# Layer-0 mixer schedule: attention head norms as separate steps, earlier gates and clear, direct SiLU on half of Q, later weight splits

A Trainium2 kernel in raw Bass, reviewed for correctness before it was run.

## The reference

~~~python
import math
import jax, jax.numpy as jnp
from jax import lax
import numpy as np
D_MODEL = 1024
BATCH = 1
SEQ = 512
DEPTH = 2
N_EVEN = (DEPTH + 1) // 2
N_ODD = DEPTH // 2
MIX_WIDTH = D_MODEL
EPS = 1e-6
HG_DIM = 128
HG_WIDTH = MIX_WIDTH // 2
HG_HEADS = HG_WIDTH // HG_DIM
DA_HEAD_DIM = 64
DA_V_DIM = 2 * DA_HEAD_DIM
DA_WIDTH = MIX_WIDTH - HG_WIDTH
DA_HEADS = DA_WIDTH // DA_V_DIM
DA_QK_WIDTH = DA_HEADS * 2 * DA_HEAD_DIM
Q_BLOCK = 128
GLA_HEADS = 4
GLA_DK = MIX_WIDTH // 2 // GLA_HEADS
GLA_DV = MIX_WIDTH // GLA_HEADS
GLA_GATE_RANK = 16
GLA_TAU = 16.0
CHUNK = 64
N_GROUPS = 4
EXPERTS_PER_GROUP = 4
N_EXPERTS = N_GROUPS * EXPERTS_PER_GROUP
TOP_K = 2
D_EXPERT = D_MODEL // 2
EVEN_SIZES = (HG_WIDTH, HG_WIDTH, HG_WIDTH, HG_WIDTH, DA_QK_WIDTH, DA_QK_WIDTH, DA_WIDTH)
EVEN_IN = 3584
ODD_SIZES = (GLA_HEADS * GLA_DK, GLA_HEADS * GLA_DK, GLA_HEADS * GLA_DV, MIX_WIDTH, GLA_GATE_RANK)
ODD_IN = 3088
kernel_name = 'hybrid_hgrn2_diffattn_gla_hmoe'
def rms_norm(x, w):
    xf = x.astype(jnp.float32)
    y = xf * lax.rsqrt(jnp.mean(xf * xf, axis=-1, keepdims=True) + EPS)
    return (y * w.astype(jnp.float32)).astype(x.dtype)
def split_cols(p, sizes):
    idx = np.cumsum(sizes)[:-1].tolist()
    return jnp.split(p, idx, axis=-1)
def split_heads(a, n_heads):
    b, t, _ = a.shape
    return a.reshape(b, t, n_heads, -1).transpose(0, 2, 1, 3)
def merge_heads(a):
    b, h, t, d = a.shape
    return a.transpose(0, 2, 1, 3).reshape(b, t, h * d)
def chunk_gated_linear_attention(q, k, v, log_f):
    b, h, t, dk = q.shape
    dv = v.shape[-1]
    n = t // CHUNK
    def to_chunks(a):
        return jnp.moveaxis(a.reshape(b, h, n, CHUNK, a.shape[-1]), 2, 0)
    qc, kc, vc, gc = (to_chunks(a.astype(jnp.float32)) for a in (q, k, v, log_f))
    causal = jnp.tril(jnp.ones((CHUNK, CHUNK), dtype=bool))
    def step(state, inp):
        qi, ki, vi, gi = inp
        cum = jnp.cumsum(gi, axis=-2)
        rel = cum[..., :, None, :] - cum[..., None, :, :]
        decay = jnp.exp(jnp.where(causal[:, :, None], rel, -jnp.inf))
        scores = jnp.sum(qi[..., :, None, :] * ki[..., None, :, :] * decay, axis=-1)
        o_intra = jnp.einsum('bhij,bhjv->bhiv', scores, vi)
        o_inter = jnp.einsum('bhid,bhdv->bhiv', qi * jnp.exp(cum), state)
        last = cum[..., -1:, :]
        k_dec = ki * jnp.exp(last - cum)
        new_state = jnp.exp(last[..., 0, :])[..., None] * state + jnp.einsum('bhjd,bhjv->bhdv', k_dec, vi)
        return new_state, o_intra + o_inter
    s0 = jnp.zeros((b, h, dk, dv), jnp.float32)
    _, o = lax.scan(step, s0, (qc, kc, vc, gc))
    o = jnp.moveaxis(o, 0, 2).reshape(b, h, t, dv)
    return o.astype(v.dtype)
def differential_attention(q1, q2, k1, k2, v, lam):
    scale = DA_HEAD_DIM ** -0.5
    t = q1.shape[2]
    outs = []
    for blk in range(t // Q_BLOCK):
        s, e = blk * Q_BLOCK, (blk + 1) * Q_BLOCK
        mask = jnp.arange(e)[None, :] <= jnp.arange(s, e)[:, None]
        def probs(q, k):
            sc = jnp.einsum('bhqd,bhkd->bhqk', q[:, :, s:e], k[:, :, :e]).astype(jnp.float32) * scale
            return jax.nn.softmax(jnp.where(mask, sc, -jnp.inf), axis=-1)
        w = probs(q1, k1) - lam * probs(q2, k2)
        outs.append(jnp.einsum('bhqk,bhkv->bhqv', w.astype(v.dtype), v[:, :, :e]))
    return jnp.concatenate(outs, axis=2)
def hgrn2_diff_mixer(h, w_in, w_out, lb, hg_o_norm, q_norm, k_norm, lam_vecs, subln, lam_init):
    b, t, _ = h.shape
    hg_q, hg_f, hg_i, hg_g, da_q, da_k, da_v = split_cols(h @ w_in, EVEN_SIZES)
    lb_h = lb.reshape(HG_HEADS, 1, HG_DIM)
    fl = split_heads(hg_f, HG_HEADS).astype(jnp.float32)
    log_f = jnp.log(lb_h + (1.0 - lb_h) * jax.nn.sigmoid(fl))
    key_in = (1.0 - lb_h) * jax.nn.sigmoid(-fl)
    q_hg = jax.nn.silu(split_heads(hg_q, HG_HEADS)) * (HG_DIM ** -0.5)
    o_hg = chunk_gated_linear_attention(q_hg, key_in, split_heads(hg_i, HG_HEADS), log_f)
    o_a = merge_heads(rms_norm(o_hg, hg_o_norm)) * jax.nn.silu(hg_g)
    dq = rms_norm(da_q.reshape(b, t, DA_HEADS, 2, DA_HEAD_DIM), q_norm)
    dk = rms_norm(da_k.reshape(b, t, DA_HEADS, 2, DA_HEAD_DIM), k_norm)
    q1, q2 = dq[..., 0, :].transpose(0, 2, 1, 3), dq[..., 1, :].transpose(0, 2, 1, 3)
    k1, k2 = dk[..., 0, :].transpose(0, 2, 1, 3), dk[..., 1, :].transpose(0, 2, 1, 3)
    lv = lam_vecs.astype(jnp.float32)
    lam = jnp.exp(jnp.sum(lv[0] * lv[1])) - jnp.exp(jnp.sum(lv[2] * lv[3])) + lam_init
    o_da = differential_attention(q1, q2, k1, k2, split_heads(da_v, DA_HEADS), lam)
    o_b = merge_heads(rms_norm(o_da, subln)) * (1.0 - lam_init)
    return jnp.concatenate([o_a, o_b], axis=-1) @ w_out
def gla_mixer(h, w_in, w_alpha, b_alpha, o_norm, w_out):
    q, k, v, g, a = split_cols(h @ w_in, ODD_SIZES)
    log_alpha = jax.nn.log_sigmoid((a @ w_alpha).astype(jnp.float32) + b_alpha.astype(jnp.float32)) / GLA_TAU
    o = chunk_gated_linear_attention(split_heads(q, GLA_HEADS) * (GLA_DK ** -0.5), split_heads(k, GLA_HEADS),
                                     split_heads(v, GLA_HEADS), split_heads(log_alpha, GLA_HEADS))
    o = merge_heads(rms_norm(o, o_norm)) * jax.nn.silu(g)
    return o @ w_out
def hierarchical_moe(h, w_group, b_group, w_router, b_router, w_gate, w_up, w_down):
    b, t, d = h.shape
    hf = h.reshape(b * t, d)
    grp_p = jax.nn.softmax((hf @ w_group).astype(jnp.float32) + b_group.astype(jnp.float32), axis=-1)
    g_sel = jnp.argmax(grp_p, axis=-1)
    g_w = jnp.take_along_axis(grp_p, g_sel[:, None], axis=-1)
    logits_all = jnp.einsum('nd,gde->nge', hf, w_router).astype(jnp.float32) + b_router.astype(jnp.float32)
    exp_logits = jnp.take_along_axis(logits_all, g_sel[:, None, None], axis=1)[:, 0]
    top_p, top_i = lax.top_k(jax.nn.softmax(exp_logits, axis=-1), TOP_K)
    weights = g_w * top_p / jnp.sum(top_p, axis=-1, keepdims=True)
    expert_id = g_sel[:, None] * EXPERTS_PER_GROUP + top_i
    combine = jnp.sum(jax.nn.one_hot(expert_id, N_EXPERTS, dtype=jnp.float32) * weights[..., None], axis=1)
    combine = combine.astype(h.dtype)
    y = jnp.zeros_like(hf)
    for e in range(N_EXPERTS):
        act = jax.nn.silu(hf @ w_gate[e]) * (hf @ w_up[e])
        y = y + combine[:, e:e + 1] * (act @ w_down[e])
    return y.reshape(b, t, d)
def setup_inputs(seed: int = 0) -> dict:
    key = jax.random.key(seed)
    ks = jax.random.split(key, 24)
    def nrm(k, shape, scale):
        return jax.random.normal(k, shape, jnp.float32) * scale
    out_scale = (2 * DEPTH) ** -0.5
    dsc = D_MODEL ** -0.5
    return {
        'x': nrm(ks[0], (BATCH, SEQ, D_MODEL), 1.0),
        'attn_norm': 1.0 + nrm(ks[1], (DEPTH, D_MODEL), 0.02),
        'ffn_norm': 1.0 + nrm(ks[2], (DEPTH, D_MODEL), 0.02),
        'even_w_in': nrm(ks[3], (N_EVEN, D_MODEL, EVEN_IN), dsc),
        'even_w_out': nrm(ks[4], (N_EVEN, MIX_WIDTH, D_MODEL), MIX_WIDTH ** -0.5 * out_scale),
        'hg_lb_logits': nrm(ks[5], (N_EVEN, HG_WIDTH), 0.5),
        'hg_o_norm': 1.0 + nrm(ks[6], (N_EVEN, HG_DIM), 0.02),
        'da_q_norm': 1.0 + nrm(ks[7], (N_EVEN, DA_HEAD_DIM), 0.02),
        'da_k_norm': 1.0 + nrm(ks[8], (N_EVEN, DA_HEAD_DIM), 0.02),
        'da_lambda': nrm(ks[9], (N_EVEN, 4, DA_HEAD_DIM), 0.1),
        'da_subln': 1.0 + nrm(ks[10], (N_EVEN, DA_V_DIM), 0.02),
        'odd_w_in': nrm(ks[11], (N_ODD, D_MODEL, ODD_IN), dsc),
        'gla_w_alpha': nrm(ks[12], (N_ODD, GLA_GATE_RANK, GLA_HEADS * GLA_DK), GLA_GATE_RANK ** -0.5),
        'gla_b_alpha': nrm(ks[13], (N_ODD, GLA_HEADS * GLA_DK), 0.1),
        'gla_o_norm': 1.0 + nrm(ks[14], (N_ODD, GLA_DV), 0.02),
        'odd_w_out': nrm(ks[15], (N_ODD, MIX_WIDTH, D_MODEL), MIX_WIDTH ** -0.5 * out_scale),
        'moe_w_group': nrm(ks[16], (DEPTH, D_MODEL, N_GROUPS), dsc),
        'moe_b_group': nrm(ks[17], (DEPTH, N_GROUPS), 0.01),
        'moe_w_router': nrm(ks[18], (DEPTH, N_GROUPS, D_MODEL, EXPERTS_PER_GROUP), dsc),
        'moe_b_router': nrm(ks[19], (DEPTH, N_GROUPS, EXPERTS_PER_GROUP), 0.01),
        'moe_w_gate': nrm(ks[20], (DEPTH, N_EXPERTS, D_MODEL, D_EXPERT), dsc),
        'moe_w_up': nrm(ks[21], (DEPTH, N_EXPERTS, D_MODEL, D_EXPERT), dsc),
        'moe_w_down': nrm(ks[22], (DEPTH, N_EXPERTS, D_EXPERT, D_MODEL), D_EXPERT ** -0.5 * out_scale),
    }
def reference(x, attn_norm, ffn_norm, even_w_in, even_w_out, hg_lb_logits, hg_o_norm, da_q_norm, da_k_norm,
              da_lambda, da_subln, odd_w_in, gla_w_alpha, gla_b_alpha, gla_o_norm, odd_w_out,
              moe_w_group, moe_b_group, moe_w_router, moe_b_router, moe_w_gate, moe_w_up, moe_w_down):
    lb_sm = jax.nn.softmax(hg_lb_logits.astype(jnp.float32), axis=0)
    lb_all = jnp.cumsum(lb_sm, axis=0) - lb_sm[0:1]
    for layer in range(DEPTH):
        j = layer // 2
        h = rms_norm(x, attn_norm[layer])
        if layer % 2 == 0:
            lam_init = 0.8 - 0.6 * math.exp(-0.3 * layer)
            mix = hgrn2_diff_mixer(h, even_w_in[j], even_w_out[j], lb_all[j], hg_o_norm[j], da_q_norm[j],
                                   da_k_norm[j], da_lambda[j], da_subln[j], lam_init)
        else:
            mix = gla_mixer(h, odd_w_in[j], gla_w_alpha[j], gla_b_alpha[j], gla_o_norm[j], odd_w_out[j])
        x = x + mix
        h = rms_norm(x, ffn_norm[layer])
        x = x + hierarchical_moe(h, moe_w_group[layer], moe_b_group[layer], moe_w_router[layer],
                                 moe_b_router[layer], moe_w_gate[layer], moe_w_up[layer], moe_w_down[layer])
    return x
_drawn_inputs = setup_inputs
def setup_inputs(seed=0):
    import zlib
    import numpy as np
    out = dict(_drawn_inputs(seed))
    spreads = {}
    factors = {'ffn_norm': 3.005,
     'hg_o_norm': 5.322,
     'da_q_norm': 6.65,
     'da_k_norm': 6.897,
     'da_lambda': 6.163,
     'da_subln': 4.738,
     'gla_b_alpha': 3.956,
     'gla_o_norm': 7.126,
     'moe_b_group': 7.994,
     'moe_b_router': 7.217}
    for name, (base, spread) in spreads.items():
        noise = np.random.default_rng([zlib.crc32(name.encode()), seed]).standard_normal(out[name].shape)
        drawn = base * np.exp(spread * noise) if base else spread * noise
        out[name] = __import__('jax').numpy.asarray(drawn.astype(out[name].dtype))
    for name, factor in factors.items():
        out[name] = (out[name] * factor).astype(out[name].dtype)
    return out
~~~

## The kernel before

This version passed the check below.

Parts that the change does not touch are left out, as marked.

~~~python
from contextlib import ExitStack
import concourse.bass as bass
from concourse import mybir
F32 = mybir.dt.float32
F32R = mybir.dt.float32r
I32 = mybir.dt.int32
U8 = mybir.dt.uint8
ALU = mybir.AluOpType
ACT = mybir.ActivationFunctionType
AX = mybir.AxisListType.X
P = 128
EPS = 1e-6
NEG = -1e30
class PsumBanks:
    def __init__(self, full, free):
        self.full, self.free = full, free
        self.count = [0] * 8
        self.last = [None] * 8
        self.uses = {}
    def plan(self, key, banks):
        s = banks[0]
        before = sorted({self.last[b] for b in banks if self.last[b] is not None})
# ... lines 23 to 61 left out
def build(nc, t):
    x_in = t["x"]
    B, T, D = x_in.shape
    NT = T // P
    KD = D // P
    NL = t["attn_norm"].shape[0]
    HW = t["hg_lb_logits"].shape[1]
    NH = 4
    DK = P
    DVS = (t["hg_o_norm"].shape[1], t["gla_o_norm"].shape[1])
    DA_D = t["da_q_norm"].shape[1]
    RANK = t["gla_w_alpha"].shape[1]
    NG, EPG = t["moe_w_group"].shape[2], t["moe_w_router"].shape[3]
    NE = NG * EPG
    NR = NG + NE
    DE = t["moe_w_gate"].shape[3]
    CAP = 96
    NX = (2 * T - 1) // CAP
    NB = NE + NX
    NBC = 32
    NEVER = (NE - 1) * CAP
    FULLS = T // CAP
    GC = 512
    LAM0 = 0.2
    QSCALE = float(DK) ** -0.5
    DASCALE = float(DA_D) ** -0.5
    GATE_SCALE = 1.0 / 16.0
    LEVELS = 7
    assert NG == EPG
    assert (B, NT, KD, NL, HW, DE, NH * DVS[1]) == (1, 4, 8, 2, 512, 512, D) and NB <= NBC
    EVEN = [("dv", 6), ("dq", 4), ("dk", 5), ("f", 1), ("q", 0), ("v", 2), ("g", 3)]
    ODD = [("v", 2), ("q", 0), ("k", 1), ("v2", 3), ("g", 4), ("g2", 5)]
    MIX = [EVEN, ODD]
    first_group = [0, len(EVEN) + 2]
    def mixer_steps(l):
        units = [("proj", l, k, u) for k, _ in MIX[l] for u in range(4)]
        halves = {u: [("half", *u[1:]), u] for u in units}
        levels = []
        for e in range(LEVELS + 1):
            for p in range(2):
                levels.append(([("put", l, e - 1, p), ("upd", l, e, p)] if e else []) + [("mm", l, e, p)])
        last = [(k, l, e, p) for p in range(2) for k, e in (("put", LEVELS), ("upd", LEVELS + 1))]
        steps = []
        if l == 0:
            da = [("da", l, i) for i in range(NT * NH + 3)]
            mid = units[4:20]
            for n, unit in enumerate(mid):
                before = mid[n - 1] if n else unit
                stats, dT, fk = [], [], []
                if n and before[2] in ("dq", "dk"):
                    stats, dT = [(k, *before[1:]) for k in ("sum", "stage")], [("dT", *before[1:])]
                elif unit[2] == "q":
                    fk = ([("gates", l)] if unit[3] == 0 else []) + [("fk", l, unit[3])]
                if n < 6:
                    steps += stats + (halves[unit] if unit[3] == NT - 1 else [unit]) + dT
                else:
                    steps += (stats[:1] + [halves[unit][0], da[2 * (n - 6)]] + stats[1:] + fk + [unit] + dT
                              + da[2 * n - 11:2 * n - 10])
            steps += [("silu", l), ("cum", l)]
            fill = [h for u in units[20:] for h in halves[u]]
            weighted = [("gw", *u[1:]) for u in units[24:]]
            steps += levels[0] + levels[1]
            for n in range(2, 16):
                if n % 4:
                    steps.append(fill.pop(0))
                steps += levels[n]
            dS = [("dS", l, i) for i in range(NT - 1)]
            out = [("out", l, i) for i in range(NT)]
            steps += [fill.pop(0)] + last + [fill.pop(0), ("inter", l), fill.pop(0)] + weighted[0:2]
            steps += [dS[0], dS[1], out[0], fill.pop(0), ("norm", l, 0), dS[2], out[1], fill.pop(0)] + weighted[2:4]
        else:
            steps += ([("alpha", l)] + units[4:6] + [("alpha2", l), units[6]] + halves[units[7]] + [units[8], ("fx", l)]
                      + units[9:11] + halves[units[11]] + [("cum", l)])
            rest = units[12:]
            def weighted(n):
                return [("gw", *rest[n][1:])] if rest[n][2] in ("g", "g2") else []
            for n, unit in enumerate(rest):
                if n < 8:
                    steps += levels[2 * n] + halves[unit][:1] + (weighted(n - 1) if n else []) + levels[2 * n + 1] + [unit]
                elif n == 8:
                    steps += weighted(n - 1) + halves[unit][:1] + last + [unit]
                elif n == 9:
                    steps += [unit] + weighted(n - 1) + [("inter", l)]
                elif n == 10:
                    steps += [halves[unit][0], ("dS", l, 0), unit] + weighted(n - 1) + [("dS", l, 1)]
                else:
                    steps += ([halves[unit][0], ("dS", l, 2), ("out", l, 0), unit] + weighted(n - 1)
                              + [("norm", l, 0), ("out", l, 1)] + weighted(n))
        out, norm, oT, wo = ([(*k, i) for i in range(NT)] for k in (("out", l), ("norm", l), ("oT", l), ("wo", l, 0)))
        half = [("wo half", l, 0, i) for i in range(NT)]
        steps += [oT[0], out[2], norm[1], half[0], norm[2], oT[1], out[3], wo[0], norm[3], half[1], oT[2], wo[1],
                  half[2], oT[3], wo[2], wo[3]]
        n = 2 * l + 1
        hs, xTs, routes = ([(*k, i) for i in range(NT)] for k in (("h", n), ("xT", l), ("route", l)))
        wo = [("wo", l, 1, i) for i in range(NT)]
        steps += [("first", l, 0), wo[0], wo[1], hs[0], xTs[0], wo[2], hs[1], xTs[1], routes[0], ("wo half", l, 1, 3),
                  hs[2], xTs[2], routes[1], wo[3], routes[2], xTs[3], hs[3], routes[3], ("first", l, 1)]
        return steps
    def norm_steps(n):
        u = [("proj", n // 2, MIX[n // 2][0][0], i) for i in range(NT)]
        halves = [("half", *k[1:]) for k in u]
        x, stat, h, hT = ([(kind, n, i) for i in range(NT)] for kind in ("x", "stat", "h", "hT"))
        own = [("split", n // 2, 0, q) for q in range(4)]
        if n == 0:
            return [stat[0], stat[1], h[0], own[0], hT[0], *own[1:], h[1], halves[0], hT[1], stat[2], h[2], u[0], hT[2], stat[3],
                    h[3], u[1], hT[3], u[2], halves[3], u[3]]
        p = [("p", n, i) for i in range(NT)]
        return [x[0], x[1], p[0], own[0], stat[0], h[0], p[1], own[1], hT[0], own[2], own[3], stat[1], halves[0], h[1],
                x[2], p[2], hT[1], stat[2], u[0], h[2], x[3], p[3], hT[2], stat[3], u[1], h[3], hT[3], u[2],
                halves[3], u[3]]
    sums = [[("x", 0), ("x", 1), ("p", 0), ("p", 1), ("x", 2), ("p", 2), ("x", 3), ("p", 3)],
            [("x", 0), ("x", 1), ("x", 2), ("p", 0), ("p", 1), ("x", 3), ("p", 2), ("p", 3)]]
    def x_count(l, kind, i):
        if kind == "wo":
            return 4 * NT * l + i + 1
        upto = sums[l][:sums[l].index((kind, i)) + 1]
        return 4 * NT * l + NT + sum(2 if k == "x" else 1 for k, _ in upto)
    def with_splits(l, steps):
        names = [k for k, _ in MIX[l]]
        out = []
        def next_group(s):
            g = names.index(s[2]) if s[0] == "proj" else len(names) + s[2]
            return [("split", l, g + 1, q) for q in range(4)] if g < len(names) + 1 else [()] * 4
        for s in steps:
            unit = s[0] in ("proj", "wo")
            if unit and s[3] >= NT - 2:
                q = 2 * (s[3] - NT + 2)
                out += [k for k in next_group(s)[q:q + 2] if k]
            out.append(s)
        return out
    STEPS = [with_splits(l, norm_steps(2 * l) + mixer_steps(l)) for l in range(NL)]
    NBK = [NH * dv // GC for dv in DVS]
    ctx = ExitStack()
    with ctx:
        base = nc.sbuf_base
        base += -base % 64
        cursor = [base]
        def at(name, shape, dt, offset):
            return nc.alloc_sbuf_tensor_at(name, shape, dt, offset=offset)
        def size_of(shape, dt):
            n = 1 if dt == U8 else 4
            for s in shape[1:]:
                n *= s
            return n + (-n % 64)
        def sb(name, shape, dt=F32):
# ... lines 207 to 209 left out
        def sem(name):
            return ctx.enter_context(nc.semaphore(name))
        x = sb("x_sb", [P, NT, D])
        KB = 1024
        ring = cursor[0]
        cursor[0] += 56 * KB
        raw = [at(f"group_w{j}", [P, KD, GC], F32, ring + 16 * KB * j) for j in range(2)]
        raw_lo = [at(f"group_low{j}", [P, KD, GC], F32R, ring + 16 * KB * j) for j in range(2)]
        PIECES = 6
        g_hi = at("group_high", [P, PIECES, 2, GC], F32R, ring + 32 * KB)
        etmp = sb("exp_tmp", [P, 2, GC])
        ident = sb("ident", [P, P])
        masks = sb("level_masks", [P, LEVELS + 1, P], U8)
# ... lines 223 to 233 left out
        lb = sb("lower_bound", [P, 4 * NH])
        onw = sb("o_norm_w", [P, DVS[1]])
        subw = sb("subln_w", [P, DVS[0]])
        dqw = sb("da_q_w", [P, 1])
        dkw = sb("da_k_w", [P, 1])
        lamv = sb("lambda_vecs", [P, 4 * DA_D])
        lam = sb("lambda", [P, 4])
        balpha = sb("b_alpha", [P, NH])
        walpha = sb("w_alpha", [P, NH * DK])
# ... lines 243 to 255 left out
        sm = sb("score_sum", [P, 2, 2])
        rs = sb("score_rec", [P, NT * NH, 2])
        r0sq = sb("score_rec_sq", [P, NH])
        eid = sb("eid", [P, 16], I32)
# ... lines 260 to 265 left out
        Q, K, C = ar("Q", 48, [P, NH, T]), ar("K", 56, [P, NH, T]), ar("C", 64, [P, NH, T])
        keT = ar("keT", 64, [P, NT - 1, NH * P])
        G = ar("G", 72, [P, NT, D])
# ... lines 269 to 274 left out
        AT = ar("AT", 96, [P, NT, NH, P])
        S = [[ar(f"S{l}_{i}", kb, [P, NH, DVS[l]]) for i, kb in enumerate(kbs)]
             for l, kbs in enumerate(((104, 106, 108), (104, 108, 88)))]
        QE = Q[:].rearrange("p h n -> p (h n)")
# ... lines 279 to 282 left out
        def wgtT(par):
            return G[:, par, 0:GC]
        def stag(par):
            return G[:, 2 + par, 0:GC]
        xg = ar("xg", 16, [P, D])
        xgTh, xgTl = ar("xgT_high", 20, [P, 2, KD, CAP], F32R), ar("xgT_low", 26, [P, 2, KD, CAP], F32R)
        xgT = ar("xgT", 20, [P, KD, CAP])
        whi = ar("weight_high", 64, [P, 2, KD, GC], F32R)
        yg = [at(f"yg{k}", [P, D], F32, o) for k, o in enumerate(
            [arena + (48 + 4 * k) * KB for k in range(4)] + [ring + 48 * KB, ring + 52 * KB, arena + 68 * KB, arena + 72 * KB])]
# ... lines 293 to 306 left out
        for name, shape in dict(
            L=[NT, NR], ge=[NT * (NG + 1), NG, NG], dif=[NT * (NG + 1), NG, NG], cnt=[NT * (NG + 1), NG],
# ... lines 309 to 322 left out
        PS = ctx.enter_context(nc.psum_tensor("PS", [P, 8, GC], F32))
        hbuf = [nc.dram_tensor(f"h_rows{l}", (T, D), F32).ap() for l in range(NL)]
        ybuf = [nc.dram_tensor(f"y_rows{l}", (NB * CAP, D), F32).ap() for l in range(NL)]
# ... lines 326 to 465 left out
        SPLITS = 4
        KS = KD // SPLITS
        GATE, DOWN, UP, LAST = 2, 3, 4, 3 * NE - 1
# ... lines 469 to 475 left out
        LOWS = 3 * SPLITS - 1
# ... lines 477 to 614 left out
        def _(pool):
# ... lines 616 to 648 left out
            def gather_outputs(l, rows):
                for k in range(2 * NT):
                    i, c = divmod(k, 2)
                    if k == 5:
                        bk.wait_full(pool, ("actT", l), NE - 1)
                    pool.indirect_dma_start(yg[k][:], None, ybuf[l][0:rows], bass.IndirectOffsetOnAxis(
                        slot[:, c, i:i + 1], 0)).then_inc(yg_sem[k], 16)
            for l in range(NL):
                for s in STEPS[l]:
                    if s == ("dT", 0, "dq", 0):
                        store_zeros()
                    if s[0] == "h":
                        power(xrs[:, s[2]:s[2] + 1])
                    elif s[0] == "sum":
                        power(dstd[:, s[3] % 2])
                    elif s[0] == "norm" or s[0] == "da" and s[2] >= 3 and (s[2] - 3) % NH == NH - 1:
                        power(rstd[:, 0:NH])
                pool.wait_ge(idx_ready, l + 1)
                pool.wait_ge(h_stored, 16 * NT * (l + 1))
                pool.sem_inc(gather_issued, 1)
                pool.indirect_dma_start(xg[0:CAP, :], None, hbuf[l][:], bass.IndirectOffsetOnAxis(idx[:, 1:2], 0)
                                        ).then_inc(gathered, 16)
                def next_rows(b):
                    bk.wait_full(pool, ("xgT", l), b - 1)
                    gather(l, b, idxcol_ready, b + (l * (NE - 2) - 1), gathered)
                def up_low(b, par):
                    w, hi, lo = parts(l, UP, par, SPLITS - 1)
                    pool.wait_ge(w_hi, b * (3 * SPLITS) + high_count(l, UP, SPLITS - 1))
                    pool.tensor_tensor(lo, w, hi.bitcast(F32), ALU.subtract).then_inc(w_lo_pool, 1)
                next_rows(2)
                next_rows(3)
# ... lines 680 to 702 left out
        def _(sc):
# ... lines 704 to 717 left out
            def row_stat(n, i):
# ... lines 719 to 722 left out
                sc.wait_ge(sq_done, NT * n + i + 1)
            def head_norm(key, dv, copy=None):
                nbk = NH * dv // GC
                z = PS[:, bk.uses[key][0]:bk.uses[key][0] + nbk, :]
                bk.wait_full(sc, key)
                take_etmp()
                if copy is not None:
                    link(act_(copy.unsqueeze(1), z, ACT.Copy))
                    link(act_(etmp[:, 0:nbk], z, ACT.Square))
                    sc.sem_inc(e_ready, 1)
# ... lines 733 to 736 left out
            for l in range(NL):
                def high(p0, b=0, par=0, which=range(SPLITS)):
                    wait_loaded(sc, l, p0, b, par)
                    for part in which:
                        w, hi, _ = parts(l, p0, par, part)
                        act_(hi, w, ACT.Copy).then_inc(w_hi, 1)
                for s in STEPS[l]:
                    kind = s[0]
                    if kind == "first":
                        if s[2] == 0:
                            bk.wait_full(sc, ("oT", l, NT - 1, 1))
# ... lines 748 to 750 left out
                    elif kind == "split":
# ... lines 752 to 761 left out
                        if g and q >= 2:
                            sc.wait_ge(piece_done, 2 * (g - 1) + q - 1)
                        act_(hi, w, ACT.Copy).then_inc(g_hi_ready, 1)
                    elif kind == "alpha":
                        sc.wait_ge(par2, 16 * 3)
                        act_(wah[:], wa[:], ACT.Copy).then_inc(wa_ready, 1)
                    elif kind == "stat":
                        _, n, i = s
# ... lines 770 to 774 left out
                    elif kind in ("hT", "oT", "xT"):
                        i = s[2]
                        cols = slice(i * P, (i + 1) * P)
                        if in_parts(s):
                            for g in range(2):
                                bk.wait_full(sc, (*s, g))
                                act_(hTh[:, 4 * g:4 * g + 4, cols], bank((*s, g)).rearrange("p (k n) -> p k n", k=4),
                                     ACT.Copy).then_inc(hTh_ready, 1)
                        else:
                            key = (*s, 0)
                            bk.wait_full(sc, key)
                            link(act_(xT[:, 0:4, cols], bank(key).rearrange("p (k n) -> p k n", k=4), ACT.Copy))
                            sc.sem_inc(hT_a, 1)
                            sc.sem_inc(bk.freed(key), 1)
                    elif kind == "alpha2":
                        param(onw[:], t["gla_o_norm"].broadcast_to([P, DVS[1]]), on_loaded)
                        sc.wait_ge(z_ready, NH)
                        link(act_(zab[:, 1], zab[:, 1], ACT.Exp, scale=-1.0))
                        act_(zab[:, 1], zab[:, 1], ACT.Ln, bias=1.0).then_inc(ln_ready, 1)
                    elif kind == "fx":
                        sc.wait_ge(ln_ready, 2)
                        act_(C[:], C[:], ACT.Exp, scale=GATE_SCALE).then_inc(f_ready, 1)
                    elif kind == "proj":
                        _, _, what, u = s
                        bk.wait_full(sc, s)
                        z = bank(s)
                        if what in ("dq", "dk"):
                            take_etmp()
                            act_(etmp[:, 0], z, ACT.Square).then_inc(e_ready, 1)
                        else:
                            if what == "f":
                                sc.wait_ge(zero_stored, 16 * NL)
                                link(act_(C[:, u], z, ACT.Copy))
                            elif what == "q" and l == 0:
                                link(act_(Q[:, u], z, ACT.Copy))
                            elif what in ("g", "g2"):
                                c0 = GC if what == "g2" else 0
                                link(act_(G[:, u, c0:c0 + GC], z, ACT.Silu))
                            elif what == "v":
                                link(act_(h[:, u, 0:GC], z, ACT.Copy))
                            elif what in ("v2", "dv"):
                                link(act_(h[:, u, GC:D], z, ACT.Copy))
                            else:
                                dst, scale = (Q, 1.0) if what == "q" else (K, QSCALE)
                                link(act_(dst[:, u], z, ACT.Copy, scale=scale))
                            sc.sem_inc(QKV_a, 1)
                            sc.sem_inc(bk.freed(s), 1)
                    elif kind == "gates":
                        act_(K[:], C[:], ACT.Sigmoid, scale=-1.0).then_inc(gates_ready, 1)
                        sc.wait_ge(gates_ready, 1)
                        act_(C[:], C[:], ACT.Sigmoid).then_inc(gates_ready, 1)
                    elif kind == "silu":
                        for p in range(2):
                            act_(Q[:, 2 * p:2 * p + 2], Q[:, 2 * p:2 * p + 2], ACT.Silu).then_inc(silu_ready, 1)
                    elif kind == "dT":
                        what, u = s[2:]
                        bk.wait_full(sc, s)
                        dst, w = (dqT, dqw) if what == "dq" else (dkT, dkw)
                        link(act_(dst[:, :, u * P:(u + 1) * P], bank(s).rearrange("p (h n) -> p h n", h=NH),
                             ACT.Copy, scale=w[:, 0:1]))
                        sc.sem_inc(daT, 1)
                        sc.sem_inc(bk.freed(s), 1)
                    elif kind == "inter":
                        for i in range(NT - 1):
                            key = (*s, i)
                            bk.wait_full(sc, key)
                            link(act_(keT[:, i], bank(key), ACT.Copy))
                            sc.sem_inc(keT_ready, 1)
                            sc.sem_inc(bk.freed(key), 1)
                    elif kind == "norm":
                        head_norm(("out", *s[1:]), DVS[l])
                    elif kind == "wo" and s[2] == 1:
                        i = s[3]
                        sc.wait_ge(x_new, x_count(l, "wo", i))
                        row_stat(2 * l + 1, i)
                    elif kind == "da":
                        i = s[2]
                        if i == 0:
# ... lines 853 to 855 left out
                        if 0 <= j < NT * NH:
                            n = (j // NH + 1) * P
                            key = ("wT", j)
                            bk.wait_full(sc, key)
                            link(act_(wgtT(j % 2)[:, 0:n], bank(key)[:, 0:n], ACT.Copy))
                            sc.sem_inc(wT_ready, 1)
                            sc.sem_inc(bk.freed(key), 1)
# ... lines 863 to 874 left out
                        if i >= 0 and i % NH == NH - 1:
                            head_norm(("pv", i // NH), DVS[0], G[:, i // NH, GC:D])
                sc.wait_ge(r_gl, l + 1)
                act_(rt["eg"][:], rt["eg"][:], ACT.Exp).then_inc(r_eg, 1)
                sc.wait_ge(r_x2, l + 1)
                act_(rt["e2"][:], rt["e2"][:], ACT.Exp).then_inc(r_e2, 1)
                def rows_T(b, par):
                    key = ("xgT", l)
                    bk.wait_full(sc, key, b)
                    act_(xgTh[:, par].rearrange("p (g k) n -> p g (k n)", g=2), PS[:, 4:6, 0:4 * CAP], ACT.Copy).then_inc(xgTh_ready, 1)
                def silu(b):
                    bk.wait_full(sc, ("gate", l), b)
                    if l or not isinstance(b, int) or b:
                        sc.wait_ge(act_ready, b + l * NE)
                    link(act_(ex[0:CAP], bank(("gate", l))[0:CAP], ACT.Silu))
                    sc.sem_inc(ex_ready, 1)
                    sc.sem_inc(bk.freed(("gate", l)), 1)
                def block_act(b, par):
# ... lines 893 to 898 left out
                    bk.wait_full(sc, key, b)
                    act_(actTh[:].rearrange("p k n -> p (k n)"), bank(key)[:, 0:4 * CAP], ACT.Copy
                         ).then_inc(actTh_ready, 1)
                    if not last:
                        silu(b + 1)
                        high(UP, b, par)
                    if not (is_int and b >= NE - 2):
# ... lines 906 to 909 left out
                    if last:
                        bk.wait_full(sc, key, b)
                        for c in range(2):
                            link(act_(y_last[0:CAP, c * GC:(c + 1) * GC], PS[0:CAP, 2 + c], ACT.Copy))
                            sc.sem_inc(y_ready, 1)
                        sc.sem_inc(bk.freed(key), 1)
                        return
                    if l or not is_int or b:
                        sc.wait_ge(y_stored, b * 16 + 16 * l * (NE - 1))
                    bk.wait_full(sc, key, b)
                    link(act_(yb[0:CAP].rearrange("p (c n) -> p c n", c=2), PS[0:CAP, 2:4], ACT.Copy))
                    sc.sem_inc(bk.freed(key), 1)
                    sc.dma_start(ybuf[l][bass.ds(b * CAP, CAP), :], yb[0:CAP, :]).then_inc(y_stored, 16)
                    if is_int and b == NE - 2:
                        high(LAST)
                rows_T(0, 0)
                silu(0)
                high(GATE, which=range(0, 2))
                rows_T(1, 1)
# ... lines 929 to 936 left out
                with sc.If(more > 0):
                    sc.wait_ge(y_stored, 16 * (NE - 1) * (l + 1))
                    with sc.Fori(0, NX) as b:
# ... lines 940 to 944 left out
                        sc.wait_ge(ov_pe[l], b * 4 + 3)
                        act_(ex[0:CAP], PS[0:CAP, 0, :], ACT.Silu).then_inc(ov_act[l], 1)
                        sc.wait_ge(ov_pe[l], b * 4 + 4)
                        act_(actT[:].rearrange("p k n -> p (k n)"), PS[:, 6, 0:4 * CAP], ACT.Copy
# ... lines 949 to 958 left out
        def _(pe):
            pe.wait_ge(consts, 11)
            n_st = 0
            def three(out, pairs, first, final):
                (ah, al), (bh, bl) = pairs
                pe.matmul(out, ah, bh, start=first, stop=False)
# ... lines 965 to 977 left out
            for l in range(NL):
# ... lines 979 to 981 left out
                for s in STEPS[l]:
# ... lines 983 to 1075 left out
                    elif kind == "dS":
                        i = s[2]
                        dv = DVS[l]
                        if i == 0:
                            pe.wait_ge(QKV_a, max(v for k, v in qkv_no.items() if k[1] == l and k[2] in ("v", "v2")))
                        pe.wait_ge(keT_ready, (NT - 1) * l + i + 1)
                        bk.acquire(pe, s)
# ... lines 1083 to 1104 left out
                    elif kind == "da":
# ... lines 1106 to 1108 left out
                        if i == 0:
                            pe.wait_ge(QKV_a, qkv_no[("proj", 0, "dv", 3)])
                        if i < NT * NH:
                            ti, c = divmod(i, NH)
# ... lines 1113 to 1181 left out
                M = rt["M"]
# ... lines 1183 to 1310 left out
        def _(ve):
# ... lines 1312 to 1318 left out
            def rsqrt(dst, sums, n):
                roots[0] += 1
                ts(dst, sums, 1.0 / n, EPS, ALU.mult, ALU.add).then_inc(mean_ready, 1)
                ve.wait_ge(root_ready, roots[0])
            def head_norm(z, dv, outer, dst, factor=None):
                if factor is not None:
                    link(tt(r0sq[:], factor, factor, ALU.mult))
# ... lines 1326 to 1385 left out
            for l in range(NL):
# ... lines 1387 to 1391 left out
                for s in STEPS[l]:
                    kind = s[0]
                    if kind == "h":
# ... lines 1395 to 1401 left out
                        stt(h[:, i], x[:, i], xrs[:, i:i + 1], normw[:], ALU.mult, ALU.mult).then_inc(h_ready, 1)
                    elif kind == "first" and s[2] == 0:
                        first_low(0, range(SPLITS))
                        ve.wait_ge(rw_loaded, 16 * (NG + 4) * (l + 1))
# ... lines 1406 to 1454 left out
                    elif kind == "gw":
                        _, _, what, u = s
                        if what == "g" and u == 0:
                            ve.wait_ge(on_loaded, 16 * (l + 1))
                        ve.wait_ge(QKV_a, qkv_no[("proj", *s[1:])])
                        c0 = GC if what == "g2" else 0
                        dv = DVS[l]
                        gd = G[:, u, c0:c0 + GC].rearrange("p (h n) -> p h n", n=dv)
                        link(tt(gd, gd, onw[:, 0:dv].unsqueeze(1).broadcast_to([P, GC // dv, dv]), ALU.mult))
                    elif kind == "sum":
                        u = s[3]
# ... lines 1466 to 1470 left out
                    elif kind == "stage":
                        _, _, what, u = s
                        key = ("proj", *s[1:])
                        n_st[0] += 1
                        ve.wait_ge(root_ready, stage_root(what, u))
                        if n_st[0] > 2:
                            prev = ("dT", 0, "dq" if n_st[0] - 3 < NT else "dk", (n_st[0] - 3) % NT)
                            bk.wait_full(ve, prev)
                        link(tt(stag(u % 2).rearrange("p (g n) -> p g n", n=DA_D),
                                bank(key).rearrange("p (g n) -> p g n", n=DA_D),
                                dstd[:, u % 2].unsqueeze(2).broadcast_to([P, 8, DA_D]), ALU.mult))
                        ve.sem_inc(st_ready, 1)
                        ve.sem_inc(bk.freed(key), 1)
                    elif kind == "cum":
                        if l == 0:
                            ve.wait_ge(silu_ready, 2)
                        else:
                            ve.wait_ge(QKV_a, qkv_no[("proj", l, "k", NH - 1)])
                        ve.sem_inc(X_ready, 1)
                        if l == 1:
                            ve.wait_ge(f_ready, 1)
                        link(ve.memset(AT[:], 0.0))
                    elif kind == "fk":
                        c = s[2]
                        ve.wait_ge(gates_ready, 2)
                        ts(K[:, c], K[:, c], lb[:, 3 * NH + c:3 * NH + c + 1], None, ALU.mult)
                        link(ts(C[:, c], C[:, c], lb[:, 2 * NH + c:2 * NH + c + 1], lb[:, NH + c:NH + c + 1],
                                ALU.mult, ALU.add))
                    elif kind == "upd":
                        _, _, e, p = s
                        for c in (2 * p, 2 * p + 1):
                            bk.wait_full(ve, ("mm", l, e - 1, p, c))
                        hs = slice(2 * p, 2 * p + 2)
                        if e == 1:
                            tt(Q[:, hs], Q[:, hs], C[:, hs], ALU.mult).then_inc(X_ready, 1)
                        else:
                            half = 1 << (e - 2)
                            Qv, Kv = (a[:, hs].rearrange("p h (m c j) -> p (h m) c j", c=2, j=half) for a in (Q, K))
                            G_s = decays[e - 2][:, hs].rearrange("p h (m c) -> p (h m) c", c=2)
                            shape = [P, NH * T // (4 * half), half]
                            tt(Qv[:, :, 1], Qv[:, :, 1], G_s[:, :, 0:1].broadcast_to(shape), ALU.mult)
                            tt(Kv[:, :, 0], Kv[:, :, 0], G_s[:, :, 1:2].broadcast_to(shape), ALU.mult).then_inc(X_ready, 1)
                            link(tt(decays[e - 1][:, hs].rearrange("p h m -> p (h m)"), G_s[:, :, 0], G_s[:, :, 1], ALU.mult))
                    elif kind == "put":
                        _, _, e, p = s
                        for c in (2 * p, 2 * p + 1):
                            key = ("mm", *s[1:], c)
                            bk.wait_full(ve, key)
                            if e == 0:
                                m = masks[:, LEVELS].unsqueeze(1).broadcast_to([P, NT, P])
                                link(ve.copy_predicated(AT[:, :, c], m, bank(key).rearrange("p (i n) -> p i n", i=NT)))
                            else:
                                half = 1 << (e - 1)
                                a = AT[:, :, c].rearrange("p i (m two j) -> p i m two j", two=2, j=half)[:, :, :, 1]
                                m = odd_half(masks[:, e - 1], e).unsqueeze(1).broadcast_to([P, NT, P // (2 * half), half])
                                z = bank(key)[:, 0:T // 2].rearrange("p (i m j) -> p i m j", i=NT, j=half)
                                link(ve.copy_predicated(a, m, z))
                            ve.sem_inc(bk.freed(key), 1)
                            ve.sem_inc(put_done, 1)
                    elif kind == "dS":
                        i = s[2]
                        dv = DVS[l]
                        bk.wait_full(ve, s)
                        for c in range(NH):
# ... lines 1535 to 1541 left out
                        ve.sem_inc(bk.freed(s), 1)
                    elif kind == "norm":
                        i = s[2]
                        dv = DVS[l]
                        s = ("out", *s[1:])
                        head_norm(wide(s, dv), dv, lambda c: G[:, i, c * dv:(c + 1) * dv], G[:, i, 0:NH * dv])
                        ve.sem_inc(bk.freed(s), 1)
                    elif kind == "da":
# ... lines 1550 to 1556 left out
                            key = ("score", i)
                            bk.wait_full(ve, key)
                            s0 = bk.uses[key][0]
                            diag = PS[:, s0:s0 + 2, n - P:n]
                            link(tt(diag, diag, negmask[:].unsqueeze(1).broadcast_to([P, 2, P]), ALU.add))
                            link(red(mx[:, i % 2], PS[:, s0:s0 + 2, 0:n], AX, ALU.max))
                            ts(nb[:, i % 2], mx[:, i % 2], -DASCALE, None, ALU.mult).then_inc(nb_ready, 1)
                        i -= 1
                        if 0 <= i < NT * NH:
                            n = (i // NH + 1) * P
                            ve.wait_ge(p_ready, i + 1)
                            link(ve.reciprocal(rs[:, i], sm[:, i % 2]))
                            link(stt(rs[:, i, 1:2], rs[:, i, 1:2], lam[:, 3:4], sm[:, i % 2, 0:1], ALU.mult, ALU.mult))
                            p0, p1 = (prob[:, i % 2, c, 0:n] for c in range(2))
                            stt(p0, p1, rs[:, i, 1:2], p0, ALU.mult, ALU.add).then_inc(wgt_ready, 1)
                        i -= 2
                        if i >= 0 and i % NH == NH - 1:
                            ti = i // NH
                            head_norm(G[:, ti, GC:D], DVS[0], lambda c: subw[:], G[:, ti, GC:D], rs[:, ti * NH:(ti + 1) * NH, 0])
                    elif kind == "wo":
                        _, _, c, i = s
                        bk.wait_full(ve, s)
                        xs = x[:, i, c * GC:(c + 1) * GC]
                        link(tt(xs, bank(s), xs, ALU.add))
                        ve.sem_inc(bk.freed(s), 1)
                        if c == 1:
                            ve.sem_inc(x_new, 1)
                r = {k: v[:] for k, v in rt.items()}
                key = ("route", l)
                bk.wait_full(ve, key)
                link(tt(r["L"], bank(key)[:, 0:NT * NR].rearrange("p (i n) -> p i n", n=NR),
                        xrs[:].unsqueeze(2).broadcast_to([P, NT, NR]), ALU.mult))
                ve.sem_inc(bk.freed(key), 1)
                link(tt(r["L"], r["L"], rb[:].unsqueeze(1).broadcast_to([P, NT, NR]), ALU.add))
# ... lines 1591 to 1646 left out
                def times_up(b):
                    ve.wait_ge(ex_ready, b + (l * NE + 1))
                    if l or not isinstance(b, int) or b:
                        s_, n_, _ = bk.uses[("actT", l)]
                        ve.wait_ge(bk.full[s_], b + (n_ - 1))
# ... lines 1652 to 1755 left out
_INS = ['x', 'attn_norm', 'ffn_norm', 'even_w_in', 'even_w_out', 'hg_lb_logits', 'hg_o_norm', 'da_q_norm',
        'da_k_norm', 'da_lambda', 'da_subln', 'odd_w_in', 'gla_w_alpha', 'gla_b_alpha', 'gla_o_norm', 'odd_w_out',
        'moe_w_group', 'moe_b_group', 'moe_w_router', 'moe_b_router', 'moe_w_gate', 'moe_w_up', 'moe_w_down']
def kernel(**inputs):
# ... lines 1760 to 1765 left out
    for name in _INS:
        a = _np.ascontiguousarray(inputs[name])
        arrays[f"in_{name}"] = a
        t[name] = nc.dram_tensor(f"in_{name}", a.shape, _mybir.dt.from_np(a.dtype), kind="ExternalInput").ap()
    t["out"] = nc.dram_tensor("out_x", inputs["x"].shape, _mybir.dt.float32, kind="ExternalOutput").ap()
# ... lines 1771 to 1774 left out
~~~

## The change

The change rebalances the engines while layer 0's differential attention overlaps its projections. Attention head norms become separate "da norm" steps that run later on Vector and Pool, and the gate work moves ahead of each attention step. The clear of AT moves off the critical "cum" step, and two Q heads take SiLU straight from PSUM. The high/low weight splits queued behind the f and q projections are held back until the following attention step or the second level-0 score matmul, so that they do not delay evacuation.

~~~diff
--- before.py
+++ after.py
@@ -114,18 +114,22 @@
                     fk = ([("gates", l)] if unit[3] == 0 else []) + [("fk", l, unit[3])]
                 if n < 6:
                     steps += stats + (halves[unit] if unit[3] == NT - 1 else [unit]) + dT
                 else:
-                    steps += (stats[:1] + [halves[unit][0], da[2 * (n - 6)]] + stats[1:] + fk + [unit] + dT
-                              + da[2 * n - 11:2 * n - 10])
-            steps += [("silu", l), ("cum", l)]
+                    first, second = da[2 * (n - 6)], da[2 * n - 11:2 * n - 10]
+                    steps += stats[:1] + [halves[unit][0]] + fk + [first] + stats[1:] + [unit] + dT + second
+                    steps += {9: [("da norm", l, 0)], 12: [("da norm", l, 1)], 13: [("da norm", l, 2)],
+                              14: [("silu", l), ("clear", l)]}.get(n, [])
+            steps += [("cum", l)]
             fill = [h for u in units[20:] for h in halves[u]]
             weighted = [("gw", *u[1:]) for u in units[24:]]
             steps += levels[0] + levels[1]
             for n in range(2, 16):
                 if n % 4:
                     steps.append(fill.pop(0))
                 steps += levels[n]
+                if n == 9:
+                    steps.append(("da norm", l, 3))
             dS = [("dS", l, i) for i in range(NT - 1)]
             out = [("out", l, i) for i in range(NT)]
             steps += [fill.pop(0)] + last + [fill.pop(0), ("inter", l), fill.pop(0)] + weighted[0:2]
             steps += [dS[0], dS[1], out[0], fill.pop(0), ("norm", l, 0), dS[2], out[1], fill.pop(0)] + weighted[2:4]
@@ -177,18 +181,25 @@
         upto = sums[l][:sums[l].index((kind, i)) + 1]
         return 4 * NT * l + NT + sum(2 if k == "x" else 1 for k, _ in upto)
     def with_splits(l, steps):
         names = [k for k, _ in MIX[l]]
-        out = []
+        out, late = [], []
         def next_group(s):
             g = names.index(s[2]) if s[0] == "proj" else len(names) + s[2]
             return [("split", l, g + 1, q) for q in range(4)] if g < len(names) + 1 else [()] * 4
         for s in steps:
             unit = s[0] in ("proj", "wo")
             if unit and s[3] >= NT - 2:
                 q = 2 * (s[3] - NT + 2)
-                out += [k for k in next_group(s)[q:q + 2] if k]
+                own = [k for k in next_group(s)[q:q + 2] if k]
+                if ("half", *s[1:]) in steps and s[2] in ("f", "q") and l == 0:
+                    late = own
+                else:
+                    out += own
             out.append(s)
+            if late and (s[0] == "da" or s == ("mm", l, 0, 1)) and s[0] != out[-2][0]:
+                out += late
+                late = []
         return out
     STEPS = [with_splits(l, norm_steps(2 * l) + mixer_steps(l)) for l in range(NL)]
     NBK = [NH * dv // GC for dv in DVS]
     ctx = ExitStack()
@@ -660,9 +671,9 @@
                     if s[0] == "h":
                         power(xrs[:, s[2]:s[2] + 1])
                     elif s[0] == "sum":
                         power(dstd[:, s[3] % 2])
-                    elif s[0] == "norm" or s[0] == "da" and s[2] >= 3 and (s[2] - 3) % NH == NH - 1:
+                    elif s[0] in ("norm", "da norm"):
                         power(rstd[:, 0:NH])
                 pool.wait_ge(idx_ready, l + 1)
                 pool.wait_ge(h_stored, 16 * NT * (l + 1))
                 pool.sem_inc(gather_issued, 1)
@@ -805,9 +816,9 @@
                             if what == "f":
                                 sc.wait_ge(zero_stored, 16 * NL)
                                 link(act_(C[:, u], z, ACT.Copy))
                             elif what == "q" and l == 0:
-                                link(act_(Q[:, u], z, ACT.Copy))
+                                link(act_(Q[:, u], z, ACT.Copy if u < 2 else ACT.Silu))
                             elif what in ("g", "g2"):
                                 c0 = GC if what == "g2" else 0
                                 link(act_(G[:, u, c0:c0 + GC], z, ACT.Silu))
                             elif what == "v":
@@ -823,10 +834,9 @@
                         act_(K[:], C[:], ACT.Sigmoid, scale=-1.0).then_inc(gates_ready, 1)
                         sc.wait_ge(gates_ready, 1)
                         act_(C[:], C[:], ACT.Sigmoid).then_inc(gates_ready, 1)
                     elif kind == "silu":
-                        for p in range(2):
-                            act_(Q[:, 2 * p:2 * p + 2], Q[:, 2 * p:2 * p + 2], ACT.Silu).then_inc(silu_ready, 1)
+                        act_(Q[:, 0:2], Q[:, 0:2], ACT.Silu).then_inc(silu_ready, 1)
                     elif kind == "dT":
                         what, u = s[2:]
                         bk.wait_full(sc, s)
                         dst, w = (dqT, dqw) if what == "dq" else (dkT, dkw)
@@ -1482,14 +1492,17 @@
                         ve.sem_inc(st_ready, 1)
                         ve.sem_inc(bk.freed(key), 1)
                     elif kind == "cum":
                         if l == 0:
-                            ve.wait_ge(silu_ready, 2)
+                            ve.wait_ge(silu_ready, 1)
+                            ve.wait_ge(QKV_a, qkv_no[("proj", l, "q", NH - 1)])
                         else:
                             ve.wait_ge(QKV_a, qkv_no[("proj", l, "k", NH - 1)])
                         ve.sem_inc(X_ready, 1)
                         if l == 1:
                             ve.wait_ge(f_ready, 1)
+                            link(ve.memset(AT[:], 0.0))
+                    elif kind == "clear":
                         link(ve.memset(AT[:], 0.0))
                     elif kind == "fk":
                         c = s[2]
                         ve.wait_ge(gates_ready, 2)
@@ -1568,12 +1581,11 @@
                             link(ve.reciprocal(rs[:, i], sm[:, i % 2]))
                             link(stt(rs[:, i, 1:2], rs[:, i, 1:2], lam[:, 3:4], sm[:, i % 2, 0:1], ALU.mult, ALU.mult))
                             p0, p1 = (prob[:, i % 2, c, 0:n] for c in range(2))
                             stt(p0, p1, rs[:, i, 1:2], p0, ALU.mult, ALU.add).then_inc(wgt_ready, 1)
-                        i -= 2
-                        if i >= 0 and i % NH == NH - 1:
-                            ti = i // NH
-                            head_norm(G[:, ti, GC:D], DVS[0], lambda c: subw[:], G[:, ti, GC:D], rs[:, ti * NH:(ti + 1) * NH, 0])
+                    elif kind == "da norm":
+                        ti = s[2]
+                        head_norm(G[:, ti, GC:D], DVS[0], lambda c: subw[:], G[:, ti, GC:D], rs[:, ti * NH:(ti + 1) * NH, 0])
                     elif kind == "wo":
                         _, _, c, i = s
                         bk.wait_full(ve, s)
                         xs = x[:, i, c * GC:(c + 1) * GC]
~~~

## The check

The check is the build for the chip, then a run in the instruction-level simulator with its race detector on. The run must end, and the outputs must be finite and agree with the reference within bounds. The ways it can end:

A. it passes
B. a data race: two accesses to the same memory (SBUF, PSUM or DRAM) that nothing orders, a PSUM bank conflict among them
C. a semaphore race: a wait that different increments can meet, or an increment or clear that is not ordered with a wait and can change what the wait sees
D. deadlock or hang: instructions wait on each other for ever, whether the build finds the cycle, the simulator stops, or the run times out
E. NaN or inf turns up in an output or on the way
F. wrong values: finite, but they differ from the reference by more than the check allows
G. a read of memory that was never written or still holds another tile's data, or an access out of bounds
H. the build refuses the kernel: no space, an operand or instruction that the hardware rules do not allow, or a check of the builder such as low-precision accumulation
I. the chip stops the program with an error

## The review, before the run

**Head norms.**
- Scalar still fills G and etmp for pv 0..3 at da[6], da[10], da[14] and da[18]. Vector now consumes them after da[7], da[13], da[15] and level entry 9.
- Each consumption precedes Scalar's next `take_etmp()` in step order, so etmp forms no cycle.
- Pool's `s[0] in ("norm", "da norm")` walks the same list as Vector, so `mean_ready` and `root_ready` pair up.
- All eight "sum" steps finish by n=8, before the first da norm, so `stage_root` should not move.
- `rs` has a slot for every (block, head), so late reading is safe. The da norms still precede every ("norm", 0, i).

**Gates and fk.** Scalar has copied f3 before `gates`, and `fk` waits for `gates_ready` 2. Moving them ahead of da[12] needs nothing of da[12]. Safe.

**Silu.** Heads 0 and 1 are copied at n=12 and n=13, then SiLU'd in place after n=14. Heads 2 and 3 take SiLU from PSUM. `cum` waits for `silu_ready` 1 and for QKV_a of q3, which covers all four heads. Safe in the shown code.

**Clear.** AT lies at arena offset 96 and probably shares bytes with an attention buffer in the omitted lines.
- If that buffer is dqT or dkT, Vector has already waited for score 15 in da[15], so the memset is ordered.
- If it is prob, PE's transpose of prob 15 in da[17] is not waited for, and there is a race. The layout is not visible.

**Weight splits: least trust.** `with_splits` now parks the splits belonging to f2, f3, q2 and q3 in `late`. It releases them under

`if late and (s[0] == "da" or s == ("mm", l, 0, 1)) and s[0] != out[-2][0]:`

The current step is already appended, so `out[-2]` is the step before it.
- f2: the next step is da[9] and `out[-2]` is a "proj". Released.
- f3: the same at da[11]. Released.
- q2: the same at da[17]. Released: ("split",0,5,0) and ("split",0,5,1).
- q3: at n=15 the second slice is da[19:20], which is empty because `da` has 19 entries. da[18] has already passed. What follows is cum, mm(0,0,0), mm(0,0,1).

At mm(0,0,1) the middle clause is true. However, `steps += levels[0] + levels[1]` puts mm(0,0,0) directly before it, and for e=0 each of those lists holds only its "mm". So `out[-2][0]` is "mm", the last clause is false, and nothing is released.

No "da" step comes later ("da norm" is another string), and nothing flushes `late` after the loop. ("split",0,5,2) and ("split",0,5,3) therefore vanish from STEPS[0] for every engine.

**Effect.** Group 5 is v. Its last two weight pieces, K-tiles 4..7, are never split into g_hi.
- Each split adds one to `g_hi_ready`. Scalar reaches 5·4 + 2 = 22.
- PE's wait is in omitted lines. The numbering style in `piece_done, 2 * (g - 1) + q - 1` suggests position formulas. Half v0 is then satisfied at 22, but the rest of v0 needs 23 and 24.
- The next increments are ("split",0,6,0) and ("split",0,6,1), which are placed just before v2 in the list.
- Scalar must first pass ("proj",0,"v",0), where `bk.wait_full(sc, s)` waits for PE to finish v0. PE waits for Scalar's count and Scalar waits for PE's bank.
- Vector then stalls on the next `mm` bank. Nothing else in the shown code raises `g_hi_ready`.

The Trainium skill's "Debugging Trainium Hangs" lists an unsatisfiable set of semaphore waits first among the usual causes of kernel-level hangs, and this is one.

If counts came from a table built out of STEPS, the build could instead fail on a missing key. If PE did not wait per piece, it would read stale weights. Both look less likely.

Numerics are otherwise unchanged.

Chances: A 3%, B 5%, C 1%, D 84%, E 1%, F 2%, G 1%, H 3%, I 0%.

Forecast: D

## The result

The version deadlocked.

~~~text
DeadlockException: Deadlock detected!
simulate(): machine quiescent with 40 timeline(s) still parked — deadlock:
  core 0 I-1495: parked on SemWait { wait: SyncWait { sync_type: semaphore, id: 100, ant_name: Some("bank0_full"), wait_mode: sem_ge_imm, wait_value: Some(12), wait_reg: None }, receive_overhead_ns: 8 }
  core 0 I-1497: parked on DeviceAcquire { device: Engine { engine: Activation, component: WAIT_STAGE }, role: OTHER, parts: DeviceParts { mask: 65535, mode: 0 } }
  core 0 I-241: parked on SemWait { wait: SyncWait { sync_type: semaphore, id: 103, ant_name: Some("bank3_full"), wait_mode: sem_ge_imm, wait_value: Some(4), wait_reg: None }, receive_overhead_ns: 0 }
  core 0 I-3617: parked on DeviceAcquire { device: Engine { engine: PE, component: WAIT_STAGE }, role: OTHER, parts: DeviceParts { mask: 65535, mode: 0 } }
  core 0 I-3617: parked on SemWait { wait: SyncWait { sync_type: semaphore, id: 127, ant_name: Some("group_low_ready"), wait_mode: sem_ge_imm, wait_value: Some(23), wait_reg: None }, receive_overhead_ns: 29 }
  core 0 I-3618: parked on DeviceAcquire { device: Engine { engine: PE, component: WAIT_STAGE }, role: OTHER, parts: DeviceParts { mask: 65535, mode: 0 } }
  core 0 I-3619: parked on DeviceAcquire { device: Engine { engine: PE, component: WAIT_STAGE }, role: OTHER, parts: DeviceParts { mask: 65535, mode: 0 } }
  core 0 I-3620: parked on DeviceAcquire { device: Engine { engine: PE, component: WAIT_STAGE }, role: OTHER, parts: DeviceParts { mask: 65535, mode: 0 } }
  core 0 I-3621: parked on DeviceAcquire { device: Engine { engine: PE, component: WAIT_STAGE }, role: OTHER, parts: DeviceParts { mask: 65535, mode: 0 } }
  core 0 I-3622: parked on DeviceAcquire { device: Engine { engine: PE, component: WAIT_STAGE }, role: OTHER, parts: DeviceParts { mask: 65535, mode: 0 } }
  core 0 I-3624: parked on DeviceAcquire { device: Engine { engine: PE, component: WAIT_STAGE }, role: OTHER, parts: DeviceParts { mask: 65535, mode: 0 } }
  core 0 I-3625: parked on DeviceAcquire { device: Engine { engine: PE, component: WAIT_STAGE }, role: OTHER, parts: DeviceParts { mask: 65535, mode: 0 } }
  core 0 I-634: parked on SemWait { wait: SyncWait { sync_type: semaphore, id: 150
~~~

## The repair

A later version passed the same check. Against the failing version:

~~~diff
--- before.py
+++ after.py
@@ -190,19 +190,19 @@
             unit = s[0] in ("proj", "wo")
             if unit and s[3] >= NT - 2:
                 q = 2 * (s[3] - NT + 2)
                 own = [k for k in next_group(s)[q:q + 2] if k]
                 if ("half", *s[1:]) in steps and s[2] in ("f", "q") and l == 0:
                     late = own
                 else:
                     out += own
             out.append(s)
-            if late and (s[0] == "da" or s == ("mm", l, 0, 1)) and s[0] != out[-2][0]:
+            if late and (s[0] == "da" and out[-2][0] != "half" or s == ("mm", l, 0, 1)):
                 out += late
                 late = []
         return out
     STEPS = [with_splits(l, norm_steps(2 * l) + mixer_steps(l)) for l in range(NL)]
     NBK = [NH * dv // GC for dv in DVS]
     ctx = ExitStack()
     with ctx:
         base = nc.sbuf_base
         base += -base % 64
~~~

## Why

**The fault** is in `with_splits`. For layer 0's `f` and `q` projections, the weight splits that would stand before unit 2 or unit 3 are parked in `late`. They go back into the list only under

`if late and (s[0] == "da" or s == ("mm", l, 0, 1)) and s[0] != out[-2][0]:`

`s` has just been appended, so `out[-2]` is the step before it. Four parkings occur.

- f2 is followed by da[9], f3 by da[11] and q2 by da[17]. In each case `out[-2]` is the "proj", so the splits are released.
- q3 (n=15) takes da[18] before its unit. The slice da[19:20] after it is empty, because `da` has NT·NH + 3 = 19 entries.

After q3 come ("cum", 0), ("mm", 0, 0, 0) and ("mm", 0, 0, 1). The parenthesis holds at the last of these. But `steps += levels[0] + levels[1]` puts another "mm" directly before it, so `s[0] != out[-2][0]` is false.

No "da" follows, and nothing flushes `late` after the loop. ("split", 0, 5, 2) and ("split", 0, 5, 3) are therefore in no engine's list.

**The count.** At one increment for each split, groups 0 to 4 give 5·4 = 20, and the two splits released after da[17] make 22. The third piece of group 5, the `v` weights, is number 23. The tool prints I-3617, a PE instruction, parked on "group_low_ready" with `wait_value: Some(23)`, which is the first missing count.

**Order.** The list continues half v0, levels[2], proj v0, levels[3], levels[4], half v1, levels[5], proj v1, levels[6], half v2, levels[7], levels[8], and only then ("split", 0, 6, 0) before proj v2.

PE waits at half v0 or proj v0. The next step that could raise the count is ("split", 0, 6, 0).

- Vector has to pass `put` steps first. If PE stands in proj v0, it has not issued ("mm", 0, 1, 1), so Vector stops at ("put", 0, 1, 1) in levels[5]. If PE stands in half v0, Vector stops at ("put", 0, 1, 0) in levels[4].
- Scalar has to pass proj v0 first, where `bk.wait_full(sc, s)` needs PE to finish that unit.

So the missing split leaves PE waiting on engines that wait on PE.

**The repair** changes one line:

`if late and (s[0] == "da" and out[-2][0] != "half" or s == ("mm", l, 0, 1)):`

`and` binds tighter than `or`, so ("mm", l, 0, 1) now releases whatever is parked, whatever precedes it. The two splits land after it and before half v0. This is a cure, because the missing work is issued and the waits are unchanged.

The new `out[-2][0] != "half"` test plays no part here. All three "da" steps that meet a non-empty `late` follow a "proj".

The repair shown leaves the "da norm" steps, `clear`, the early `fk` and the direct SiLU untouched, and the later version passed, so none of them caused this stop.

**Not settled.** The lines that wait on and raise group_low_ready are left out, so whether PE stood in half v0 or proj v0 is not shown. The engines behind I-1495 and I-241 are not printed, and the message is cut off.

## On a chip

Yes: the wait for 23 has no reachable increment in the program itself, so PE would hang on a chip as well and the run would end in a timeout. This rests on the step lists in the code, and on the Trainium skill's "Debugging Trainium Hangs", which names an unsatisfiable set of semaphore waits as a usual cause of kernel-level hangs.

## The review in hindsight

The review was right, in both the cause and the letter. The deciding step was to build the real list around q3 and evaluate every clause: "So `out[-2][0]` is "mm", the last clause is false, and nothing is released." The empty slice da[19:20] and the missing flush of `late` closed the other ways out. Its count of 22 makes 23 the first one missing, and 23 is the number in the tool's message.

One detail differs. The review worked the count on `g_hi_ready`, while the parked PE instruction waits on "group_low_ready". Its sentence "Nothing else in the shown code raises `g_hi_ready`" is thus about a neighbouring semaphore. The lines that raise the latter are left out, but its wait value of 23 fits a count of the same split steps, so the reasoning carries over. It did say that PE's wait is in omitted lines.

It left one doubt open, whether the early clear of AT races with an attention buffer. The later version keeps that clear and passed the check.

## What to carry to other kernels

When a schedule generator holds steps back and releases them on a pattern of neighbouring steps, write out the actual list around every parking and evaluate the whole condition at each candidate, above all the last one, where a slice may be empty. Check that the holding list is empty when the loop ends. Then compare the number of steps emitted up to each group with the counts that the consumer waits for: here 22 were emitted before a wait for 23.
